# A change to a kernel

A Trainium2 kernel in raw Bass. Each change is traced through the code before it is run; then its result is given, and at the end why.

## The inputs

From the reference program:

~~~python
D_MODEL = 1024
BATCH = 1
SEQ = 512
DEPTH = 1
DEC_BATCH = 1
DEC_SEQ = 32
PAST_LEN = 1024
CHUNK = 64
LEFT_CHUNKS = 8
ATT_WINDOW = LEFT_CHUNKS * CHUNK
A_HEADS = 8
A_HEAD_DIM = 64
A_WIDTH = A_HEADS * A_HEAD_DIM
REL_CLIP = 128
R_HEADS = 4
R_KEY_DIM = 128
R_VAL_DIM = 128
R_WIDTH = R_HEADS * R_VAL_DIM
ROPE_BASE = 10000.0
D_FF = 4 * D_MODEL
NORM_EPS = 1e-6
GN_EPS = 1e-6
IN_SPLITS = (A_WIDTH, A_WIDTH, A_WIDTH, R_HEADS * R_KEY_DIM, R_HEADS * R_KEY_DIM, R_WIDTH, R_WIDTH, D_MODEL, D_MODEL)
IN_COLS = sum(IN_SPLITS)
IN_OFFSETS = tuple(int(o) for o in np.cumsum(IN_SPLITS)[:-1])
kernel_name = 'chunkband_relbias_attn_retention_hybrid_step'
_drawn_inputs = setup_inputs
def setup_inputs(seed: int = 0) -> dict:
    key = jax.random.key(seed)
    ks = jax.random.split(key, 18)
    def nrm(k, shape, scale):
        return scale * jax.random.normal(k, shape, jnp.float32)
    cache_len = min(ATT_WINDOW, PAST_LEN)
    return {
        'x_prompt': nrm(ks[0], (BATCH, SEQ, D_MODEL), 1.0),
        'x_sample': nrm(ks[1], (DEC_BATCH, DEC_SEQ, D_MODEL), 1.0),
        'cache_attn_k': nrm(ks[2], (DEPTH, DEC_BATCH, cache_len, A_HEADS, A_HEAD_DIM), 1.0),
        'cache_attn_v': nrm(ks[3], (DEPTH, DEC_BATCH, cache_len, A_HEADS, A_HEAD_DIM), 1.0),
        'state_retention': nrm(ks[4], (DEPTH, DEC_BATCH, R_HEADS, R_KEY_DIM, R_VAL_DIM), 1.0),
        'norm_mix_pre': 1.0 + nrm(ks[5], (DEPTH, D_MODEL), 0.05),
        'w_in': nrm(ks[6], (DEPTH, D_MODEL, IN_COLS), D_MODEL ** -0.5),
        'rel_bias_table': nrm(ks[7], (DEPTH, A_HEADS, 2 * REL_CLIP + 1), 0.5),
        'w_attn_out': nrm(ks[8], (DEPTH, A_WIDTH, D_MODEL), A_WIDTH ** -0.5),
        'w_ret_out': nrm(ks[9], (DEPTH, R_WIDTH, D_MODEL), R_WIDTH ** -0.5),
        'w_o': nrm(ks[10], (DEPTH, D_MODEL, D_MODEL), D_MODEL ** -0.5),
        'norm_mix_post': 1.0 + nrm(ks[11], (DEPTH, D_MODEL), 0.05),
        'norm_ffn_pre': 1.0 + nrm(ks[12], (DEPTH, D_MODEL), 0.05),
        'w_ff_up': nrm(ks[13], (DEPTH, D_MODEL, D_FF), D_MODEL ** -0.5),
        'w_ff_down': nrm(ks[14], (DEPTH, D_FF, D_MODEL), D_FF ** -0.5),
        'norm_ffn_post': 1.0 + nrm(ks[15], (DEPTH, D_MODEL), 0.05),
    }
def setup_inputs(seed=0):
    import zlib
    import numpy as np
    out = dict(_drawn_inputs(seed))
    spreads = {}
    factors = {}
    for name, (base, spread) in spreads.items():
        noise = np.random.default_rng([zlib.crc32(name.encode()), seed]).standard_normal(out[name].shape)
        drawn = base * np.exp(spread * noise) if base else spread * noise
        out[name] = jnp.asarray(drawn.astype(out[name].dtype))
    for name, factor in factors.items():
        out[name] = (out[name] * factor).astype(out[name].dtype)
    return out
~~~

## The kernel

This version passes the check below. Parts that the changes do not touch are left out, as marked.

~~~python
from contextlib import ExitStack
import concourse.bass as bass
import numpy as np
from concourse import mybir
D = 1024
P = 128
KT = D // P
SEQ, DEC = 512, 32
T = SEQ + DEC
HALF = T // 2
TILES = [(0, P), (P, P), (2 * P, P), (3 * P, P), (SEQ, DEC)]
AH, AD = 8, 64
PAIRS = AH // 2
CACHE = 512
RH, RD = 4, 128
CLIP = 128
TABLE = 2 * CLIP + 1
PAST = 1024
EPS = 1e-6
IN_COLS = 5632
D_FF = 4 * D
STAGE = 2 * P
RC = 136
NEG = -1.0e30
Z_AQ, Z_AK, Z_AV, Z_GATE, Z_SPARE, Z_RQ, Z_RK, Z_RV, Z_RG, Z_SLOTS = 0, 4, 8, 4, 12, 20, 24, 28, 32, 36
# ... lines 26 to 35 left out
    rope = np.zeros((P, 2, T), f)
# ... lines 37 to 51 left out
class Order:
    def __init__(self, eng, sem):
        self.eng, self.sem, self.base, self.n = eng, sem, 0, 0
    def after(self, ins):
        ins.then_inc(self.sem, 1)
        self.n += 1
        self.eng.wait_ge(self.sem, self.base + self.n)
    def flatten(self):
        self.base, self.n = self.base + self.n, 0
    def body(self, i, per):
        self.start = self.base
        self.base, self.n, self.per = self.start + i * per, 0, per
    def leave(self, count):
        assert self.n == self.per, (self.n, self.per)
        self.base, self.n = self.start + count * self.per, 0
def build(nc, a, outs):
    fp, fr = mybir.dt.float32, mybir.dt.float32r
    ALU, ACT, AX = mybir.AluOpType, mybir.ActivationFunctionType, mybir.AxisListType
    ctx = ExitStack()
    with ctx:
        def sem(name):
            return ctx.enter_context(nc.semaphore(name))
        arena_bytes = 212 * 1000
        arena = ctx.enter_context(nc.sbuf_tensor("arena", [P, arena_bytes // 4], fp))
        first = nc.sbuf_base - arena_bytes
        top = [first]
        def place(name, shape, dtype=fp, at=None):
            size = 4 * int(np.prod(shape[1:]))
            size += -size % 32
            where = top[0] if at is None else at
            if at is None:
                top[0] += size
                assert top[0] <= first + arena_bytes, (name, top[0] - first - arena_bytes)
            ends[name] = where + size
            return nc.alloc_sbuf_tensor_at(name, shape, dtype, offset=where)
# ... lines 87 to 100 left out
        rope = place("rope_sb", [P, 2, T])
# ... lines 102 to 119 left out
        bias = place("bias", [P, AH, 2 * P], at=z_at + 4 * T * Z_SPARE)
        kcT = place("kcT", [P, PAIRS, CACHE], at=ends["bias"])
        assert ends["kcT"] <= z_at + 4 * T * Z_RQ
        v_cache = place("v_cache", [P, 4, P])
        q_pad = place("q_pad", [P, 2, T])
# ... lines 125 to 129 left out
        v_nat = place("v_nat", [P, 5, P])
        att_nat = place("att_nat", [P, 5, P])
        neg_max = place("neg_max", [P, 8])
        row_sum = place("row_sum", [P, 8])
        row_inv = place("row_inv", [P, 8])
        att_end = top[0]
        top[0] = work_at
        head_c = place("head_c", [P, RC])
        gate_sig = place("gate_sig", [P, T])
        rq = place("rq", [P, T])
        rk = place("rk", [P, T])
        rv = place("rv", [P, T])
        rope_a = place("rope_a", [P, T])
        rope_b = place("rope_b", [P, T])
        rk_nat = place("rk_nat", [P, 5, P])
        rv_nat = place("rv_nat", [P, 5, P])
        ret_a = place("ret_a", [P, 4 * P + DEC])
        states = place("states", [P, 4, RD])
        state_new = place("state_new", [P, RD])
        ret_o = place("ret_o", [P, 5, RD])
        ret_n = place("ret_n", [P, 5, RD])
        gn_stats = place("gn_stats", [P, 5, 6])
        gn_mv = place("gn_mv", [P, 5, 2])
        gn_std = place("gn_std", [P, 5])
        gn_rstd = place("gn_rstd", [P, 5])
        top[0] = work_at
# ... lines 156 to 162 left out
        acc = [ctx.enter_context(nc.psum_tensor(f"acc{i}", [P, 2, 512], fp)) for i in range(2)]
        wk = ctx.enter_context(nc.psum_tensor("wk", [P, 2048], fp))
        wk_halves = [wk[:, 1024 * i:1024 * i + 1024].rearrange("p (n c) -> p n c", n=2) for i in range(2)]
        table_ext = nc.dram_tensor("table_ext", (AH, 3 * P), fp, kind="Internal").ap()
        ident_in, const_in = sem("ident_in"), sem("const_in")
        x_in = [sem(f"x_in{t}") for t in range(5)]
        w_in_sem = [sem("w_loaded0"), sem("w_loaded1")]
        cache_k_in, table_in, table_filled, table_out, hankel_in = (
            sem("cache_k_in"), sem("table_in"), sem("table_filled"), sem("table_out"), sem("hankel_in"))
        x_tr, x_copied, xg_ready, x_hi, x_lo, x_sum_act, x_sum_dve, var_clear = (
            sem("x_tr"), sem("x_copied"), sem("xg_ready"), sem("x_hi"), sem("x_lo"), sem("x_sum_act"), sem("x_sum_dve"), sem("var_clear"))
        kc_tr, kc_ready, bias_mm, bias_ready = sem("kc_tr"), sem("kc_ready"), sem("bias_mm"), sem("bias_ready")
        sum_mm, var_ready, std_ready, tok_rstd_ready, spread_mm, rstd_ready = (
            sem("sum_mm"), sem("var_ready"), sem("std_ready"), sem("tok_rstd_ready"), sem("spread_mm"), sem("rstd_ready"))
        hi_ready, lo_ready, mm_done, acc_free = sem("hi_ready"), sem("lo_ready"), sem("mm_done"), sem("acc_free")
        dve_order, act_order, pool_order = sem("dve_order"), sem("act_order"), sem("pool_order")
        pair_ready, kv_tr, k_nat_ready, v_nat_ready = sem("pair_ready"), sem("kv_tr"), sem("k_nat_ready"), sem("v_nat_ready")
        scores_mm, max_ready, probs_ready = sem("scores_mm"), sem("max_ready"), sem("probs_ready")
        pT_mm, pT_a, pT_b, pT_c = sem("pT_mm"), sem("pT_a"), sem("pT_b"), sem("pT_c")
        pv_mm, att_nat_ready, att_tr, attT_ready = sem("pv_mm"), sem("att_nat_ready"), sem("att_tr"), sem("attT_ready")
        k_out, v_out, v_cache_in = sem("k_out"), sem("v_out"), sem("v_cache_in")
        ret_const_in, gate_sig_ready, swish_ready, rotated = sem("ret_const_in"), sem("gate_sig_ready"), sem("swish_ready"), sem("rotated")
        ret_ready, rkv_tr, rk_nat_ready, rv_nat_ready = sem("ret_ready"), sem("rkv_tr"), sem("rk_nat_ready"), sem("rv_nat_ready")
        ret_s_mm, ret_a_ready, ret_o_mm, gn_var, gn_root = (
            sem("ret_s_mm"), sem("ret_a_ready"), sem("ret_o_mm"), sem("gn_var"), sem("gn_root"))
        ret_n_ready, ret_tr, retT_ready, state_out = sem("ret_n_ready"), sem("ret_tr"), sem("retT_ready"), sem("state_out")
        in_hi, in_lo, gates_ready, merge_ready, mid_hi_r, mid_lo_r = (
            sem("in_hi"), sem("in_lo"), sem("gates_ready"), sem("merge_ready"), sem("mid_hi_ready"), sem("mid_lo_ready"))
        sq_ready, sq_added = sem("sq_ready"), sem("sq_added")
        scaled_ready, x1_ready, h2_hi, h2_lo = sem("scaled_ready"), sem("x1_ready"), sem("h2_hi"), sem("h2_lo")
        relu2_ready, f_hi, f_lo = sem("relu2_ready"), sem("f_hi"), sem("f_lo")
        outT_ready, out_tr, y_stored, y_zero = sem("outT_ready"), sem("out_tr"), sem("y_stored"), sem("y_zero")
        out_nat = [sem("out_nat_even"), sem("out_nat_odd")]
        block = ctx.enter_context(nc.Block())
        CREDITS = {k_out: 32, v_out: 32, state_out: 32, attT_ready: 1, retT_ready: 1, ret_o_mm: 1, swish_ready: 1, sq_added: 2, f_lo: 2, acc_free: 2}
        G_RET, G_GATE, G_MERGE, G_WO, G_FFN = 3, 7, 11, 13, 15
        def halves(ap):
            return ap.rearrange("p (n c) -> p n c", n=2)
        def evacuated(eng, g, j):
            eng.wait_ge(acc_free, 4 * g + j + 3)
        w_in_v = a["w_in"].rearrange("(k p) n -> p k n", p=P)
        w_ao_v = a["w_attn_out"].rearrange("(k p) n -> p k n", p=P)
        w_ro_v = a["w_ret_out"].rearrange("(k p) n -> p k n", p=P)
        w_o_v = a["w_o"].rearrange("(k p) n -> p k n", p=P)
        w_up_v = a["w_ff_up"].rearrange("(k p) n -> p k n", p=P)
        w_dn_v = a["w_ff_down"].rearrange("(k p) n -> p k n", p=P)
        S_COL = {3: 0, 2: 512, 0: 896, 1: 1024, 4: 1504}
        P_COL = {0: 0, 1: P, 2: 3 * P, 3: 6 * P, 4: 10 * P}
        WIDTH = {0: P, 1: 2 * P, 2: 3 * P, 3: 4 * P, 4: CACHE + DEC}
        NEAR = {0: (0, P), 1: (0, 2 * P), 2: (P, 2 * P), 3: (2 * P, 2 * P), 4: (3 * P, P + DEC)}
        PT_COL = {3: 0, 2: 512, 0: 896, 1: 1024, 4: 1280}
        ORDER = (3, 2, 0, 1, 4)
        def x_psum(t):
            n = TILES[t][1]
            if t in (0, 1):
                return acc[t][:].rearrange("p n (k c) -> p (n k) c", k=4)
            if t in (2, 3):
                return wk[:, 1024 * (t - 2):1024 * (t - 1)].rearrange("p (k c) -> p k c", k=KT)
            return acc[0][:, 0, 0:KT * n].rearrange("p (k c) -> p k c", k=KT)
        def out_psum(m):
            return wk[:, 1024 * (m % 2):1024 * (m % 2) + 5 * P]
        @block.sync
        def _(sp):
# ... lines 226 to 228 left out
            def load(buf, src_a, src_b, col):
                sp.dma_start(w_raw[:, buf, 0:4, :], src_a[:, :, bass.ds(col, STAGE)]).then_inc(w_in_sem[buf], 16)
                sp.dma_start(w_raw[:, buf, 4:8, :], src_b[:, :, bass.ds(col, STAGE)]).then_inc(w_in_sem[buf], 16)
            def load_body(g, src_a, src_b, col):
                for buf in range(2):
                    sp.wait_ge(lo_ready, 4 * g - 2 + 2 * buf)
                    load(buf, src_a, src_b, col + STAGE * buf)
            load(0, w_in_v[:, 0:4], w_in_v[:, 4:8], 0)
            sp.dma_start(k_cache[:], a["cache_attn_k"].rearrange("(t p) c -> p t c", p=P)).then_inc(cache_k_in, 16)
            load(1, w_in_v[:, 0:4], w_in_v[:, 4:8], STAGE)
            sp.dma_start(rope[:], a["rope"]).then_inc(ret_const_in, 16)
            sp.dma_start(decay[:], a["decay"]).then_inc(ret_const_in, 16)
            sp.dma_start(state_in[:], a["state_retention"].rearrange("h d e -> d h e")).then_inc(ret_const_in, 16)
            with sp.Fori(1, G_MERGE) as g:
                load_body(g, w_in_v[:, 0:4], w_in_v[:, 4:8], 512 * g)
# ... lines 244 to 260 left out
        def _(pool):
            order = Order(pool, pool_order)
            pool.dma_start(table_row[:, 0:TABLE], a["rel_bias_table"]).then_inc(table_in, 16)
            pool.wait_ge(table_in, 16)
            pool.tensor_copy(table_row[:, TABLE:3 * P],
                             table_row[:, TABLE - 1:TABLE].to_broadcast([AH, 3 * P - TABLE])).then_inc(table_filled, 1)
            pool.wait_ge(table_filled, 1)
            pool.dma_start(table_ext, table_row[:]).then_inc(table_out, 16)
            pool.wait_ge(table_out, 16)
            pool.dma_start(hankel[:], bass.AP(table_ext.tensor, 1, [[1, P], [3 * P, AH], [1, 2 * P]])).then_inc(hankel_in, 16)
            pool.wait_ge(ret_const_in, 48)
            pool.wait_ge(acc_free, 2 + 4 * G_GATE)
            pool.wait_ge(attT_ready, PAIRS + 1)
            pool.wait_ge(k_out, 32 * PAIRS + 32)
            pool.wait_ge(v_out, 32 * PAIRS + 32)
            def row(slot):
                return z[:, bass.ds(slot, 1), :].rearrange("p a c -> p (a c)")
            def rotary(out, slot):
                order.after(pool.tensor_tensor(rope_a[:], row(slot), rope[:, 0, :], ALU.mult))
                for to, frm in ((0, RD // 2), (RD // 2, 0)):
                    ins = pool.tensor_tensor(rope_b[to:to + RD // 2, :],
                                             z[frm:frm + RD // 2, bass.ds(slot, 1), :].rearrange("p a c -> p (a c)"),
                                             rope[frm:frm + RD // 2, 1, :], ALU.mult)
                    order.after(ins)
                return pool.tensor_tensor(out[:], rope_a[:], rope_b[:], ALU.add)
            with pool.Fori(0, RH) as i:
                order.body(i, 7)
                pool.wait_ge(ret_o_mm, i + 1)
                order.after(rotary(rq, Z_RQ + i))
                rotary(rk, Z_RK + i).then_inc(rotated, 1)
                pool.wait_ge(rotated, i + 1)
                pool.wait_ge(gate_sig_ready, i + 1)
                pool.tensor_tensor(row(Z_RG + i), row(Z_RG + i), gate_sig[:], ALU.mult).then_inc(swish_ready, 1)
            order.leave(RH)
            pool.wait_ge(state_out, 32 * RH + 32)
            def add_squares(norm):
                if norm > 1:
                    pool.wait_ge(sum_mm, norm - 1)
                order.after(pool.memset(sqsum[:], 0.0))
                for m in range(KT):
                    k = KT * (norm - 1) + m
                    pool.wait_ge(sq_ready, k + 1)
                    ins = pool.tensor_tensor(sqsum[:], sqsum[:], sq[:, m % 2, :], ALU.add)
                    ins.then_inc(sq_added, 1)
                    pool.wait_ge(sq_added, k + 3)
            pool.wait_ge(mid_lo_r, KT)
            pool.memset(y_ffn[:], 0.0).then_inc(y_zero, 1)
            add_squares(1)
            pool.wait_ge(sum_mm, 1)
            order.after(pool.memset(sqsum[:], 0.0))
            for m in range(KT):
                pool.wait_ge(scaled_ready, m + 1)
                pool.tensor_tensor(xT[:, m, :], xT[:, m, :], scaled[:, m % 2, :], ALU.add).then_inc(x1_ready, 1)
                pool.wait_ge(sq_ready, KT + m + 1)
                pool.tensor_tensor(sqsum[:], sqsum[:], sq[:, m % 2, :], ALU.add).then_inc(sq_added, 1)
                pool.wait_ge(sq_added, KT + m + 3)
            add_squares(3)
            for m in range(KT):
                pool.wait_ge(scaled_ready, KT + m + 1)
                pool.tensor_tensor(y_ffn[:, m, :], xT[:, m, :], scaled[:, m % 2, :], ALU.add).then_inc(outT_ready, 1)
        @block.scalar
        def _(act):
            order = Order(act, act_order)
            def split_hi(u, v, wait_load=None):
                if wait_load is not None:
                    act.wait_ge(w_in_sem[v // 2], wait_load)
                act.activation(w_hi[:, v % 2], w_raw[:, v // 2, :, P * (v % 2):P * (v % 2) + P], ACT.Copy).then_inc(hi_ready, 1)
            def split_ahead(g, j):
                act.wait_ge(mm_done, 4 * g + j + 1)
                v = (j + 2) % 4
                split_hi(4 * g + j + 2, v, {0: 32 * (g + 1), 2: 32 * (g + 2)}.get(j))
# ... lines 332 to 350 left out
            def root(norm):
                act.wait_ge(var_ready, norm + 1)
                act.activation(tok_rstd[:, 0:5], tok_var[:, 0:5], ACT.Sqrt).then_inc(std_ready, 1)
            root(0)
            act.wait_ge(kc_tr, 1)
            act.activation(kcT[:], wk[:].rearrange("p (a b) -> p a b", a=PAIRS), ACT.Copy).then_inc(kc_ready, 1)
            with act.Fori(0, G_RET) as g:
                for j in range(4):
                    split_ahead(g, j)
            def exps(i, e):
                for k, t in enumerate(ORDER):
                    n = TILES[t][1]
                    if k in (0, 1, 3):
                        act.wait_ge(max_ready, 6 * i + 3 * e + (1, 2, 2, 3, 3)[k])
                    act.activation(probs[0:n, P_COL[t]:P_COL[t] + WIDTH[t]], wk[0:n, S_COL[t]:S_COL[t] + WIDTH[t]],
                                   ACT.Exp, bias=neg_max[0:n, t:t + 1], accum_out=row_sum[0:n, t:t + 1]).then_inc(probs_ready, 1)
            def probsT_copy(i, e):
                act.wait_ge(pT_mm, 6 * i + 3 * e + 2)
                act.activation(probsT[:, 512:1024], wk[:, 512:1024], ACT.Copy).then_inc(pT_b, 1)
            def store_kv(i):
                for nat, ready, stored, name in ((k_nat, k_nat_ready, k_out, "new_k"), (v_nat, v_nat_ready, v_out, "new_v")):
                    act.wait_ge(ready, i + 1)
                    act.dma_start(outs[name + "_prompt"].rearrange("(t p) c -> p t c", p=P)[:, :, bass.ds(P * i, P)],
                                  nat[:, 0:4, :]).then_inc(stored, 16)
                    act.dma_start(outs[name + "_sample"][:, bass.ds(P * i, P)], nat[0:DEC, 4, :]).then_inc(stored, 16)
            with act.Fori(0, PAIRS) as i:
                g = i + G_RET
                act.wait_ge(attT_ready, i + 1)
                act.dma_start(v_cache[:], a["cache_attn_v"].rearrange("(t p) c -> p t c", p=P)[:, :, bass.ds(P * i, P)])\
                    .then_inc(v_cache_in, 16)
                split_ahead(g, 0)
                act.wait_ge(kv_tr, i + 1)
                act.wait_ge(v_out, 32 * i + 32)
                act.activation(v_nat[:, 0:4, :], wk[:, 1024:1536].rearrange("p (t c) -> p t c", t=4), ACT.Copy)
                act.activation(v_nat[0:DEC, 4, :], wk[0:DEC, 1536:1664], ACT.Copy).then_inc(v_nat_ready, 1)
                split_ahead(g, 1)
                store_kv(i)
                exps(i, 0)
                probsT_copy(i, 0)
                split_ahead(g, 2)
                exps(i, 1)
                probsT_copy(i, 1)
                split_ahead(g, 3)
            act.wait_ge(attT_ready, PAIRS + 1)
            act.wait_ge(k_out, 32 * PAIRS + 32)
            act.wait_ge(v_out, 32 * PAIRS + 32)
            with act.Fori(0, RH) as i:
                g = i + G_GATE
                act.wait_ge(swish_ready, i + 1)
                split_ahead(g, 0)
                act.activation(gate_sig[:], z[:, bass.ds(Z_RG + i, 1), :].rearrange("p a c -> p (a c)"), ACT.Sigmoid)\
                    .then_inc(gate_sig_ready, 1)
                act.wait_ge(rkv_tr, i + 1)
                act.activation(rv_nat[:, 0:4, :], wk[:, 1024:1536].rearrange("p (t c) -> p t c", t=4), ACT.Copy)
                act.activation(rv_nat[0:DEC, 4, :], wk[0:DEC, 1536:1664], ACT.Copy).then_inc(rv_nat_ready, 1)
                split_ahead(g, 1)
                act.wait_ge(ret_a_ready, i + 1)
                act.dma_start(outs["new_state_prompt"][bass.ds(i, 1)].rearrange("h d e -> (h d) e"), states[:, 3, :]).then_inc(state_out, 16)
                act.dma_start(outs["new_state_sample"][bass.ds(i, 1)].rearrange("h d e -> (h d) e"), state_new[:]).then_inc(state_out, 16)
                split_ahead(g, 2)
                act.wait_ge(gn_var, i + 1)
                act.activation(gn_std[:, 0:4], gn_std[:, 0:4], ACT.Sqrt)
                act.activation(gn_std[0:DEC, 4:5], gn_std[0:DEC, 4:5], ACT.Sqrt).then_inc(gn_root, 1)
                split_ahead(g, 3)
            act.wait_ge(mm_done, 4 * G_MERGE)
            for k in range(KT):
                if k == 4:
                    act.wait_ge(retT_ready, RH + 1)
                if k == 0:
                    act.wait_ge(attT_ready, PAIRS + 1)
                act.activation(act_hi[:, k, :], z[:, k if k < 4 else Z_RQ + k - 4, :], ACT.Copy).then_inc(in_hi, 1)
            act.wait_ge(acc_free, 2 + 4 * G_MERGE)
            with act.Fori(0, 2) as i:
                for j in range(4):
# ... lines 425 to 431 left out
            with act.Fori(0, 2) as i:
                for j in range(4):
                    split_ahead(i + G_WO, j)
                    evacuated(act, i + G_WO, j)
                    act.wait_ge(sq_added, 4 * i + j + 1)
                    act.activation(sq[:, j % 2, :], y_mix[:, 4 * i + j, :], ACT.Square).then_inc(sq_ready, 1)
            root(1)
            for m in range(KT):
                act.wait_ge(x1_ready, m + 1)
                act.activation(act_hi[:, m, :], xT[:, m, :], ACT.Copy, scale=gains[:, 2, m:m + 1]).then_inc(h2_hi, 1)
                act.wait_ge(sq_added, KT + m + 1)
                act.activation(sq[:, m % 2, :], xT[:, m, :], ACT.Square).then_inc(sq_ready, 1)
            root(2)
            def up(c, i):
                for j in range(4):
                    g = G_FFN + 4 * c + i
                    split_ahead(g, j)
                    k = 8 * c + 4 * i + j
                    evacuated(act, g, j)
                    act.wait_ge(f_lo, k + 1)
                    ins = act.activation(relu2[:, j % 2, :], relu[:, j % 2, :], ACT.Square)
                    ins.then_inc(relu2_ready, 1)
                    act.wait_ge(relu2_ready, k + 1)
                    act.activation(mid_hi[:, 4 * i + j, :], relu2[:, j % 2, :], ACT.Copy).then_inc(f_hi, 1)
# ... lines 456 to 463 left out
            for m in range(KT):
                if m < KT - 2:
                    split_ahead(G_FFN + 14 + m // 4, m % 4)
                evacuated(act, G_FFN + 14 + m // 4, m % 4)
                act.wait_ge(sq_added, 2 * KT + m + 1)
                act.activation(sq[:, m % 2, :], y_ffn[:, m, :], ACT.Square).then_inc(sq_ready, 1)
            root(3)
# ... lines 471 to 475 left out
        def _(pe):
            def column_tile(g, j, hi, lo, kt=range(KT), dst=None, first_=True, last=True, before=None):
                dst = acc[j % 2] if dst is None else dst
                if first_:
                    pe.wait_ge(lo_ready, 4 * g + j + 1)
                    pe.wait_ge(acc_free, 4 * g + j + 1)
                ks = list(kt)
                for k in ks:
                    if before:
                        before(k)
                    for n in range(2):
                        cols = slice(HALF * n, HALF * n + HALF)
                        pe.matmul(dst[:, n, 0:HALF], w_hi[:, j % 2, k, :], hi[:, k, cols], start=(k == ks[0]), stop=False)
                    for n in range(2):
                        cols = slice(HALF * n, HALF * n + HALF)
                        pe.matmul(dst[:, n, 0:HALF], w_hi[:, j % 2, k, :], lo[:, k, cols], start=False, stop=False)
                    for n in range(2):
                        cols = slice(HALF * n, HALF * n + HALF)
                        ins = pe.matmul(dst[:, n, 0:HALF], w_lo[:, j % 2, k, :], hi[:, k, cols], start=False, stop=(k == ks[-1]))
                if last:
                    ins.then_inc(mm_done, 1)
            def tr(out, in_):
                n = in_.shape[0]
                return pe.transpose(out, in_, ident[0:n, 0:n])
# ... lines 500 to 514 left out
            def feature_sum(norm):
                for t, (s, n) in enumerate(TILES):
                    ins = pe.matmul(wk[0:n, 1024 + t:1025 + t], sqsum[:, s:s + n], ones[:, 0:1], start=True, stop=True)
                ins.then_inc(sum_mm, 1)
            def spread(norm):
                pe.wait_ge(tok_rstd_ready, norm + 1)
                for t, (s, n) in enumerate(TILES):
                    ins = pe.matmul(wk[:, s:s + n], tok_rstd[0:n, t:t + 1].to_broadcast([n, P]), ident[0:n, 0:n], start=True, stop=True)
                ins.then_inc(spread_mm, 1)
# ... lines 524 to 538 left out
            def scores(i, e):
                for t in ORDER:
                    s, n = TILES[t]
                    q = q_pad[:, e, s:s + n]
                    if t < 4:
                        ins = pe.matmul(wk[:, S_COL[t]:S_COL[t] + WIDTH[t]], q, k_pair[:, 0:WIDTH[t]], start=True, stop=True)
                    else:
                        pe.matmul(wk[0:n, 1504:1536], q, kcT[:, bass.ds(i, 1), 0:32].rearrange("p a c -> p (a c)"), start=True, stop=True)
                        pe.matmul(wk[0:n, 1536:2016], q, kcT[:, bass.ds(i, 1), 32:CACHE].rearrange("p a c -> p (a c)"), start=True, stop=True)
                        ins = pe.matmul(wk[0:n, 2016:2048], q, k_pair[:, SEQ:T], start=True, stop=True)
                ins.then_inc(scores_mm, 1)
# ... lines 550 to 575 left out
            def to_natural(src, col):
                for t, (s, n) in enumerate(TILES):
                    ins = tr(wk[0:n, col + P * t:col + P * t + P], src[:, s:s + n])
                return ins
            with pe.Fori(0, PAIRS) as i:
# ... lines 581 to 583 left out
                pe.wait_ge(bias_ready, 1)
                pe.wait_ge(attT_ready, i + 1)
                to_natural(k_pair, 0)
                to_natural(v_pair, 1024).then_inc(kv_tr, 1)
# ... lines 588 to 594 left out
                pe.wait_ge(att_nat_ready, 2 * i + 1)
                scores(i, 1)
                column_tile(g, 3, act_hi, act_lo)
                probs_times_v(i, 1)
                pe.wait_ge(att_nat_ready, 2 * i + 2)
                for t, (s, n) in enumerate(TILES):
                    ins = tr(wk[:, s:s + n], att_nat[0:n, t, :])
                ins.then_inc(att_tr, 1)
            with pe.Fori(0, RH) as i:
                g = i + G_GATE
                column_tile(g, 0, act_hi, act_lo)
                pe.wait_ge(ret_ready, i + 1)
                pe.wait_ge(rotated, i + 1)
                pe.wait_ge(retT_ready, i + 1)
                pe.wait_ge(attT_ready, PAIRS + 1)
                to_natural(rk, 0)
                to_natural(rv, 1024).then_inc(rkv_tr, 1)
                column_tile(g, 1, act_hi, act_lo)
                pe.wait_ge(rk_nat_ready, i + 1)
                pe.wait_ge(rv_nat_ready, i + 1)
                for t, (s, n) in enumerate(TILES):
                    pe.matmul(wk[0:n, s:s + n], rk[:, s:s + n], rq[:, s:s + n], start=True, stop=True)
                for t, (s, n) in enumerate(TILES):
                    ins = pe.matmul(wk[:, 1024 + RD * t:1024 + RD * t + RD], rk_nat[0:n, t, :], rv_nat[0:n, t, :], start=True, stop=True)
                ins.then_inc(ret_s_mm, 1)
                column_tile(g, 2, act_hi, act_lo)
                pe.wait_ge(ret_a_ready, i + 1)
                for t, (s, n) in enumerate(TILES):
                    out = wk[0:n, RD * t:RD * t + RD]
                    alone = t == 0
                    ins = pe.matmul(out, ret_a[0:n, s:s + n], rv_nat[0:n, t, :], start=True, stop=alone)
                    if t == 4:
                        ins = pe.matmul(out, rq[:, s:s + n], state_in[:, bass.ds(i, 1), :].rearrange("p a c -> p (a c)"), start=False, stop=True)
                    elif t:
                        ins = pe.matmul(out, rq[:, s:s + n], states[:, t - 1, :], start=False, stop=True)
                ins.then_inc(ret_o_mm, 1)
                column_tile(g, 3, act_hi, act_lo)
                pe.wait_ge(ret_n_ready, i + 1)
                for t, (s, n) in enumerate(TILES):
                    ins = tr(wk[:, 1024 + s:1024 + s + n], ret_n[0:n, t, :])
                ins.then_inc(ret_tr, 1)
            pe.wait_ge(retT_ready, RH + 1)
            with pe.Fori(0, 2) as i:
                for j in range(4):
                    def branch_ready(k):
                        pe.wait_ge(in_lo, k + 1)
                    column_tile(i + G_MERGE, j, act_hi, act_lo, range(4), last=False, before=branch_ready)
                    column_tile(i + G_MERGE, j, act_hi, act_lo, range(4, 8), dst=wk_halves[j % 2], first_=False, before=branch_ready)
            with pe.Fori(0, 2) as i:
                for j in range(4):
                    def merge_split(k):
                        pe.wait_ge(mid_lo_r, k + 1)
                    column_tile(i + G_WO, j, mid_hi, mid_lo, before=merge_split if j == 0 else None)
            pe.wait_ge(sq_added, KT + 2)
            feature_sum(1)
            spread(1)
            pe.wait_ge(sq_added, 2 * KT + 2)
            feature_sum(2)
            spread(2)
            def ffn(c, last):
                def h2_split(k):
                    pe.wait_ge(h2_lo, k + 1)
                with pe.Fori(0, 2) as i:
                    for j in range(4):
                        column_tile(G_FFN + 4 * c + i, j, act_hi, act_lo, before=h2_split if j == 0 else None)
                def hidden_split(k):
                    pe.wait_ge(f_lo, 8 * c + k + 3)
                with pe.Fori(0, 2) as i:
                    for j in range(4):
                        column_tile(G_FFN + 2 + 4 * c + i, j, mid_hi, mid_lo, before=hidden_split if j == 0 else None)
            with pe.Fori(0, 3) as c:
                ffn(c, False)
            ffn(3, True)
            pe.wait_ge(sq_added, 3 * KT + 2)
            feature_sum(3)
            spread(3)
# ... lines 671 to 680 left out
        def _(dve):
            order = Order(dve, dve_order)
            def copy(out, in_):
                return dve.tensor_scalar(out, in_, 1.0, None, ALU.mult)
            def split_lo(u, v):
                dve.wait_ge(hi_ready, u + 1)
                dve.tensor_tensor(w_lo[:, v % 2], w_raw[:, v // 2, :, P * (v % 2):P * (v % 2) + P],
                                  w_hi[:, v % 2].bitcast(fp), ALU.subtract).then_inc(lo_ready, 1)
            def split_ahead(g, j):
                split_lo(4 * g + j + 2, (j + 2) % 4)
            def to_z(g, j, slot):
                dve.wait_ge(mm_done, 4 * g + j + 1)
                dve.tensor_tensor(z[:, bass.ds(slot, 1), :].rearrange("p a (n c) -> p (a n) c", n=2),
                                  acc[j % 2][:, :, 0:HALF], halves(rstd[:]), ALU.mult).then_inc(acc_free, 1)
            dve.memset(tok_var[:], 1.0).then_inc(var_clear, 1)
            dve.memset(q_pad[:], 0.0)
            dve.wait_ge(const_in, 48)
            dve.wait_ge(var_clear, 1)
            for t, (s, n) in enumerate(TILES):
# ... lines 700 to 704 left out
                dve.tensor_tensor(xg[:, t % 2, :, 0:n], xT[:, :, s:s + n],
                                  gains[:, 0, :].unsqueeze(2).to_broadcast([P, KT, n]), ALU.mult).then_inc(xg_ready, 1)
                dve.wait_ge(x_hi, t + 1)
                dve.tensor_tensor(act_lo[:, :, s:s + n], xg[:, t % 2, :, 0:n], act_hi[:, :, s:s + n].bitcast(fp), ALU.subtract)\
# ... lines 709 to 712 left out
            def norm(n):
                if n:
                    dve.wait_ge(sum_mm, n)
                    dve.tensor_scalar(tok_var[:, 0:4], wk[:, 1024:1028], 1.0 / D, EPS, ALU.mult, ALU.add)
                    dve.tensor_scalar(tok_var[0:DEC, 4:5], wk[0:DEC, 1028:1029], 1.0 / D, EPS, ALU.mult, ALU.add).then_inc(var_ready, 1)
                else:
                    dve.wait_ge(x_sum_act, 2)
                    dve.wait_ge(x_sum_dve, 3)
                    dve.tensor_scalar(tok_var[:, 0:5], tok_var[:, 0:5], 1.0 / D, EPS, ALU.mult, ALU.add).then_inc(var_ready, 1)
                dve.wait_ge(std_ready, n + 1)
                dve.reciprocal(tok_rstd[:, 0:5], tok_rstd[:, 0:5]).then_inc(tok_rstd_ready, 1)
# ... lines 724 to 752 left out
            def probsT_copies(i, e):
                dve.wait_ge(pT_mm, 6 * i + 3 * e + 1)
                dve.tensor_copy(probsT[:, 0:512], wk[:, 0:512]).then_inc(pT_a, 1)
                dve.wait_ge(pT_mm, 6 * i + 3 * e + 3)
                dve.tensor_copy(probsT[:, 1024:1408], wk[:, 1024:1408])
                dve.tensor_copy(probsT[0:DEC, 1408:1440], wk[0:DEC, 1408:1440]).then_inc(pT_c, 1)
            def att_to_natural(i, e):
                dve.wait_ge(probs_ready, 10 * i + 5 * e + 5)
                dve.reciprocal(row_inv[:, 0:4], row_sum[:, 0:4])
                order.after(dve.reciprocal(row_inv[0:DEC, 4:5], row_sum[0:DEC, 4:5]))
                dve.wait_ge(pv_mm, 2 * i + e + 1)
                dve.tensor_tensor(att_nat[:, 0:4, AD * e:AD * e + AD], wk[:, 1536:1792].rearrange("p (t c) -> p t c", t=4),
                                  row_inv[:, 0:4].unsqueeze(2).to_broadcast([P, 4, AD]), ALU.mult)
                dve.tensor_scalar(att_nat[0:DEC, 4, AD * e:AD * e + AD], wk[0:DEC, 1792:1856], row_inv[0:DEC, 4:5], None, ALU.mult)\
                    .then_inc(att_nat_ready, 1)
            with dve.Fori(0, PAIRS) as i:
# ... lines 769 to 773 left out
                copy(k_pair[:], z[:, bass.ds(Z_AK + i, 1), :].rearrange("p a c -> p (a c)"))
                copy(v_pair[:], z[:, bass.ds(Z_AV + i, 1), :].rearrange("p a c -> p (a c)")).then_inc(pair_ready, 1)
                to_z(g, 0, Z_RQ + 4 * i)
                split_ahead(g, 0)
                dve.wait_ge(kv_tr, i + 1)
                dve.wait_ge(k_out, 32 * i + 32)
                dve.tensor_copy(k_nat[:, 0:4, :], wk[:, 0:512].rearrange("p (t c) -> p t c", t=4))
                dve.tensor_copy(k_nat[0:DEC, 4, :], wk[0:DEC, 512:640]).then_inc(k_nat_ready, 1)
                to_z(g, 1, Z_RQ + 4 * i + 1)
                split_ahead(g, 1)
                masked_max(i, 0)
                probsT_copies(i, 0)
                att_to_natural(i, 0)
                to_z(g, 2, Z_RQ + 4 * i + 2)
                split_ahead(g, 2)
                masked_max(i, 1)
                probsT_copies(i, 1)
                att_to_natural(i, 1)
                dve.wait_ge(att_tr, i + 1)
                copy(z[:, bass.ds(i, 1), :].rearrange("p a c -> p (a c)"), wk[:, 0:T]).then_inc(attT_ready, 1)
                to_z(g, 3, Z_RQ + 4 * i + 3)
                split_ahead(g, 3)
            order.leave(PAIRS)
            with dve.Fori(0, RH) as i:
                g = i + G_GATE
                order.body(i, 8)
                copy(head_c[:], decay[:, bass.ds(i, 1), :].rearrange("p a c -> p (a c)"))
                copy(rv[:], z[:, bass.ds(Z_RV + i, 1), :].rearrange("p a c -> p (a c)")).then_inc(ret_ready, 1)
                to_z(g, 0, Z_GATE + 4 * i)
                split_ahead(g, 0)
                dve.wait_ge(rkv_tr, i + 1)
                dve.tensor_scalar(rk_nat[:, 0:4, :], wk[:, 0:512].rearrange("p (t c) -> p t c", t=4), head_c[:, P + 1:P + 2], None, ALU.mult)
                dve.tensor_scalar(rk_nat[0:DEC, 4, :], wk[0:DEC, 512:640], head_c[0:DEC, P + 2:P + 3], None, ALU.mult).then_inc(rk_nat_ready, 1)
                to_z(g, 1, Z_GATE + 4 * i + 1)
                split_ahead(g, 1)
                dve.wait_ge(ret_s_mm, i + 1)
                dve.wait_ge(state_out, 32 * i + 32)
                dve.tensor_tensor(ret_a[:, 0:SEQ].rearrange("p (t c) -> p t c", t=4), wk[:, 0:SEQ].rearrange("p (t c) -> p t c", t=4),
                                  head_c[:, 0:P].unsqueeze(1).to_broadcast([P, 4, P]), ALU.mult)
                dve.tensor_tensor(ret_a[0:DEC, SEQ:T], wk[0:DEC, SEQ:T], head_c[0:DEC, 0:DEC], ALU.mult)
                order.after(dve.tensor_copy(states[:, 0, :], wk[:, 1024:1024 + RD]))
                for t in range(1, 4):
                    order.after(dve.scalar_tensor_tensor(states[:, t, :], states[:, t - 1, :], head_c[:, P + 3:P + 4],
                                                         wk[:, 1024 + RD * t:1024 + RD * t + RD], ALU.mult, ALU.add))
                dve.scalar_tensor_tensor(state_new[:], state_in[:, bass.ds(i, 1), :].rearrange("p a c -> p (a c)"), head_c[:, P + 4:P + 5],
                                         wk[:, 1536:1536 + RD], ALU.mult, ALU.add).then_inc(ret_a_ready, 1)
                to_z(g, 2, Z_GATE + 4 * i + 2)
                dve.wait_ge(ret_o_mm, i + 2)
                dve.tensor_scalar(ret_o[:, 0:4, :], wk[:, 0:SEQ].rearrange("p (t c) -> p t c", t=4), head_c[:, P:P + 1], None, ALU.mult)
                order.after(dve.tensor_scalar(ret_o[0:DEC, 4, :], wk[0:DEC, SEQ:SEQ + RD], head_c[0:DEC, P:P + 1], None, ALU.mult))
                for t, (s, n) in enumerate(TILES):
                    ins = dve.bn_stats(gn_stats[0:n, t, :], ret_o[0:n, t, :])
                order.after(ins)
                split_ahead(g, 2)
                for t, (s, n) in enumerate(TILES):
                    ins = dve.bn_aggr(gn_mv[0:n, t, :], gn_stats[0:n, t, :])
                order.after(ins)
                dve.tensor_scalar(gn_std[:, 0:4], gn_mv[:, 0:4, 1], EPS, None, ALU.add)
                dve.tensor_scalar(gn_std[0:DEC, 4:5], gn_mv[0:DEC, 4, 1:2], EPS, None, ALU.add).then_inc(gn_var, 1)
                dve.wait_ge(gn_root, i + 1)
                dve.reciprocal(gn_rstd[:, 0:4], gn_std[:, 0:4])
                order.after(dve.reciprocal(gn_rstd[0:DEC, 4:5], gn_std[0:DEC, 4:5]))
                for t, (s, n) in enumerate(TILES):
                    ins = dve.tensor_scalar(ret_n[0:n, t, :], ret_o[0:n, t, :], gn_mv[0:n, t, 0:1], gn_rstd[0:n, t:t + 1],
                                            ALU.subtract, ALU.mult)
                ins.then_inc(ret_n_ready, 1)
                to_z(g, 3, Z_GATE + 4 * i + 3)
                split_ahead(g, 3)
                dve.wait_ge(ret_tr, i + 1)
                dve.wait_ge(swish_ready, i + 2)
                dve.tensor_tensor(z[:, bass.ds(Z_RQ + i, 1), :].rearrange("p a c -> p (a c)"), wk[:, 1024:1024 + T],
                                  z[:, bass.ds(Z_RG + i, 1), :].rearrange("p a c -> p (a c)"), ALU.mult).then_inc(retT_ready, 1)
            order.leave(RH)
            for k in range(KT):
                dve.wait_ge(in_hi, k + 1)
                dve.tensor_tensor(act_lo[:, k, :], z[:, k if k < 4 else Z_RQ + k - 4, :], act_hi[:, k, :].bitcast(fp), ALU.subtract)\
                    .then_inc(in_lo, 1)
            with dve.Fori(0, 2) as i:
                for j in range(4):
                    m = 4 * i + j
                    dve.wait_ge(gates_ready, m + 1)
                    dve.wait_ge(mm_done, 4 * G_MERGE + m + 1)
                    dve.tensor_tensor(halves(part_a[:]), acc[j % 2][:, :, 0:HALF],
                                      z[:, bass.ds(Z_GATE + m, 1), :].rearrange("p a (n c) -> p (a n) c", n=2), ALU.mult)
                    ins = dve.tensor_tensor(halves(part_b[:]), wk_halves[j % 2][:, :, 0:HALF],
                                            z[:, bass.ds(Z_GATE + KT + m, 1), :].rearrange("p a (n c) -> p (a n) c", n=2), ALU.mult)
                    ins.then_inc(acc_free, 1)
                    evacuated(dve, i + G_MERGE, j)
                    dve.tensor_tensor(merged[:, j % 2, :], part_a[:], part_b[:], ALU.add).then_inc(merge_ready, 1)
                    split_ahead(i + G_MERGE, j)
                    dve.wait_ge(mid_hi_r, m + 1)
                    dve.tensor_tensor(mid_lo[:, bass.ds(m, 1), :].rearrange("p a c -> p (a c)"), merged[:, j % 2, :],
                                      mid_hi[:, bass.ds(m, 1), :].rearrange("p a c -> p (a c)").bitcast(fp), ALU.subtract).then_inc(mid_lo_r, 1)
            with dve.Fori(0, 2) as i:
                for j in range(4):
                    dve.wait_ge(mm_done, 4 * (i + G_WO) + j + 1)
                    copy(y_mix[:, bass.ds(4 * i + j, 1), :].rearrange("p a (n c) -> p (a n) c", n=2),
                                    acc[j % 2][:, :, 0:HALF]).then_inc(acc_free, 1)
                    split_ahead(i + G_WO, j)
            norm(1)
            def h2_low(m):
                dve.wait_ge(h2_hi, m + 1)
                dve.scalar_tensor_tensor(act_lo[:, m, :], xT[:, m, :], gains[:, 2, m:m + 1], act_hi[:, m, :].bitcast(fp),
                                         ALU.mult, ALU.subtract).then_inc(h2_lo, 1)
            for m in range(KT):
                if m >= 2:
# ... lines 880 to 886 left out
            def up(c, i):
                for j in range(4):
                    g = G_FFN + 4 * c + i
                    k = 8 * c + 4 * i + j
                    dve.wait_ge(mm_done, 4 * g + j + 1)
                    dve.scalar_tensor_tensor(halves(relu[:, j % 2, :]), acc[j % 2][:, :, 0:HALF], 0.0, halves(rstd[:]),
                                             ALU.max, ALU.mult).then_inc(acc_free, 1)
                    split_ahead(g, j)
                    dve.wait_ge(f_hi, k + 1)
                    dve.tensor_tensor(mid_lo[:, bass.ds(4 * i + j, 1), :].rearrange("p a c -> p (a c)"), relu2[:, j % 2, :],
                                      mid_hi[:, bass.ds(4 * i + j, 1), :].rearrange("p a c -> p (a c)").bitcast(fp), ALU.subtract).then_inc(f_lo, 1)
            def down_tile(g, j, m, ahead=True):
                dve.wait_ge(mm_done, 4 * g + j + 1)
                y = y_ffn[:, bass.ds(m, 1), :].rearrange("p a (n c) -> p (a n) c", n=2)
                dve.tensor_tensor(y, y, acc[j % 2][:, :, 0:HALF], ALU.add).then_inc(acc_free, 1)
                if ahead:
                    split_ahead(g, j)
# ... lines 904 to 915 left out
            def natural(m):
                dve.wait_ge(out_tr, m + 1)
                dve.tensor_copy(y_out[:, 0:4, P * m:P * m + P], out_psum(m)[:, 0:SEQ].rearrange("p (t c) -> p t c", t=4))
                dve.tensor_copy(y_out[0:DEC, 4, P * m:P * m + P], out_psum(m)[0:DEC, SEQ:5 * P]).then_inc(out_nat[0], 1)
# ... lines 920 to 927 left out
_INS = ['x_prompt', 'x_sample', 'cache_attn_k', 'cache_attn_v', 'state_retention', 'w_in', 'rel_bias_table',
        'w_attn_out', 'w_ret_out', 'w_o', 'w_ff_up', 'w_ff_down']
_GAINS = ['norm_mix_pre', 'norm_mix_post', 'norm_ffn_pre', 'norm_ffn_post']
_OUTS = [("y_prompt", (1, SEQ, D)), ("y_sample", (1, DEC, D)), ("new_k_prompt", (SEQ, AH * AD)), ("new_v_prompt", (SEQ, AH * AD)),
         ("new_state_prompt", (RH, RD, RD)), ("new_k_sample", (DEC, AH * AD)), ("new_v_sample", (DEC, AH * AD)),
         ("new_state_sample", (RH, RD, RD))]
def kernel(**inputs):
# ... lines 935 to 949 left out
    args = {n: nc.dram_tensor("in_" + n, a.shape, mybir.dt.from_np(a.dtype), kind="ExternalInput").ap() for n, a in arrays.items()}
    outs = {n: nc.dram_tensor("out_" + n, s, mybir.dt.float32, kind="ExternalOutput").ap() for n, s in _OUTS}
# ... lines 952 to 958 left out
~~~

## The check

Each version is built for the chip and then run in the instruction-level simulator with its race detector on. The run must end, and the outputs must be finite and agree with the reference within bounds. A version can fail by a data race, a semaphore race, a deadlock, NaN or inf, wrong values, a read of memory that it has not written, or a refusal by the build. The simulator fills memory that was never written with NaN and refuses most reads of bytes that still belong to an earlier tile.

## Change 1, to the kernel above

~~~diff
--- before.py
+++ after.py
@@ -139,8 +139,9 @@
         rq = place("rq", [P, T])
         rk = place("rk", [P, T])
         rv = place("rv", [P, T])
-        rope_a = place("rope_a", [P, T])
-        rope_b = place("rope_b", [P, T])
+        rope_q = place("rope_q", [P, T])
+        rope_k = place("rope_k", [P, T])
+        gate_row = place("gate_row", [P, T])
         rk_nat = place("rk_nat", [P, 5, P])
         rv_nat = place("rv_nat", [P, 5, P])
         ret_a = place("ret_a", [P, 4 * P + DEC])
@@ -181,7 +182,8 @@
         pT_mm, pT_a, pT_b, pT_c = sem("pT_mm"), sem("pT_a"), sem("pT_b"), sem("pT_c")
         pv_mm, att_nat_ready, att_tr, attT_ready = sem("pv_mm"), sem("att_nat_ready"), sem("att_tr"), sem("attT_ready")
         k_out, v_out, v_cache_in = sem("k_out"), sem("v_out"), sem("v_cache_in")
-        ret_const_in, gate_sig_ready, swish_ready, rotated = sem("ret_const_in"), sem("gate_sig_ready"), sem("swish_ready"), sem("rotated")
+        ret_const_in, gate_sig_ready, swish_ready, q_rotated = sem("ret_const_in"), sem("gate_sig_ready"), sem("swish_ready"), sem("q_rotated")
+        q_copied, gate_copied = sem("q_copied"), sem("gate_copied")
         ret_ready, rkv_tr, rk_nat_ready, rv_nat_ready = sem("ret_ready"), sem("rkv_tr"), sem("rk_nat_ready"), sem("rv_nat_ready")
         ret_s_mm, ret_a_ready, ret_o_mm, gn_var, gn_root = (
             sem("ret_s_mm"), sem("ret_a_ready"), sem("ret_o_mm"), sem("gn_var"), sem("gn_root"))
@@ -194,7 +196,7 @@
         outT_ready, out_tr, y_stored, y_zero = sem("outT_ready"), sem("out_tr"), sem("y_stored"), sem("y_zero")
         out_nat = [sem("out_nat_even"), sem("out_nat_odd")]
         block = ctx.enter_context(nc.Block())
-        CREDITS = {k_out: 32, v_out: 32, state_out: 32, attT_ready: 1, retT_ready: 1, ret_o_mm: 1, swish_ready: 1, sq_added: 2, f_lo: 2, acc_free: 2}
+        CREDITS = {k_out: 32, v_out: 32, state_out: 32, attT_ready: 1, retT_ready: 1, sq_added: 2, f_lo: 2, acc_free: 2}
         G_RET, G_GATE, G_MERGE, G_WO, G_FFN = 3, 7, 11, 13, 15
         def halves(ap):
             return ap.rearrange("p (n c) -> p n c", n=2)
@@ -273,24 +275,15 @@
             pool.wait_ge(attT_ready, PAIRS + 1)
             pool.wait_ge(k_out, 32 * PAIRS + 32)
             pool.wait_ge(v_out, 32 * PAIRS + 32)
-            def row(slot):
-                return z[:, bass.ds(slot, 1), :].rearrange("p a c -> p (a c)")
-            def rotary(out, slot):
-                order.after(pool.tensor_tensor(rope_a[:], row(slot), rope[:, 0, :], ALU.mult))
+            with pool.Fori(0, RH) as i:
+                order.body(i, 3)
+                pool.wait_ge(q_copied, i + 1)
                 for to, frm in ((0, RD // 2), (RD // 2, 0)):
-                    ins = pool.tensor_tensor(rope_b[to:to + RD // 2, :],
-                                             z[frm:frm + RD // 2, bass.ds(slot, 1), :].rearrange("p a c -> p (a c)"),
-                                             rope[frm:frm + RD // 2, 1, :], ALU.mult)
-                    order.after(ins)
-                return pool.tensor_tensor(out[:], rope_a[:], rope_b[:], ALU.add)
-            with pool.Fori(0, RH) as i:
-                order.body(i, 7)
-                pool.wait_ge(ret_o_mm, i + 1)
-                order.after(rotary(rq, Z_RQ + i))
-                rotary(rk, Z_RK + i).then_inc(rotated, 1)
-                pool.wait_ge(rotated, i + 1)
+                    order.after(pool.tensor_tensor(rope_q[to:to + RD // 2, :], rq[frm:frm + RD // 2, :], rope[frm:frm + RD // 2, 1, :], ALU.mult))
+                order.after(pool.tensor_tensor(rq[:], rq[:], rope[:, 0, :], ALU.mult))
+                pool.tensor_tensor(rq[:], rq[:], rope_q[:], ALU.add).then_inc(q_rotated, 1)
                 pool.wait_ge(gate_sig_ready, i + 1)
-                pool.tensor_tensor(row(Z_RG + i), row(Z_RG + i), gate_sig[:], ALU.mult).then_inc(swish_ready, 1)
+                pool.tensor_tensor(gate_row[:], gate_row[:], gate_sig[:], ALU.mult).then_inc(swish_ready, 1)
             order.leave(RH)
             pool.wait_ge(state_out, 32 * RH + 32)
             def add_squares(norm):
@@ -391,15 +384,11 @@
                 exps(i, 1)
                 probsT_copy(i, 1)
                 split_ahead(g, 3)
-            act.wait_ge(attT_ready, PAIRS + 1)
-            act.wait_ge(k_out, 32 * PAIRS + 32)
-            act.wait_ge(v_out, 32 * PAIRS + 32)
             with act.Fori(0, RH) as i:
                 g = i + G_GATE
-                act.wait_ge(swish_ready, i + 1)
                 split_ahead(g, 0)
-                act.activation(gate_sig[:], z[:, bass.ds(Z_RG + i, 1), :].rearrange("p a c -> p (a c)"), ACT.Sigmoid)\
-                    .then_inc(gate_sig_ready, 1)
+                act.wait_ge(gate_copied, i + 1)
+                act.activation(gate_sig[:], gate_row[:], ACT.Sigmoid).then_inc(gate_sig_ready, 1)
                 act.wait_ge(rkv_tr, i + 1)
                 act.activation(rv_nat[:, 0:4, :], wk[:, 1024:1536].rearrange("p (t c) -> p t c", t=4), ACT.Copy)
                 act.activation(rv_nat[0:DEC, 4, :], wk[0:DEC, 1536:1664], ACT.Copy).then_inc(rv_nat_ready, 1)
@@ -604,12 +593,12 @@
                 g = i + G_GATE
                 column_tile(g, 0, act_hi, act_lo)
                 pe.wait_ge(ret_ready, i + 1)
-                pe.wait_ge(rotated, i + 1)
                 pe.wait_ge(retT_ready, i + 1)
                 pe.wait_ge(attT_ready, PAIRS + 1)
                 to_natural(rk, 0)
                 to_natural(rv, 1024).then_inc(rkv_tr, 1)
                 column_tile(g, 1, act_hi, act_lo)
+                pe.wait_ge(q_rotated, i + 1)
                 pe.wait_ge(rk_nat_ready, i + 1)
                 pe.wait_ge(rv_nat_ready, i + 1)
                 for t, (s, n) in enumerate(TILES):
@@ -794,11 +783,22 @@
                 to_z(g, 3, Z_RQ + 4 * i + 3)
                 split_ahead(g, 3)
             order.leave(PAIRS)
+            dve.wait_ge(ret_const_in, 48)
+            dve.wait_ge(k_out, 32 * PAIRS + 32)
+            dve.wait_ge(v_out, 32 * PAIRS + 32)
             with dve.Fori(0, RH) as i:
                 g = i + G_GATE
-                order.body(i, 8)
+                order.body(i, 9)
+                def row(slot, frm=0, to=P):
+                    return z[frm:to, bass.ds(slot, 1), :].rearrange("p a c -> p (a c)")
+                copy(rq[:], row(Z_RQ + i)).then_inc(q_copied, 1)
                 copy(head_c[:], decay[:, bass.ds(i, 1), :].rearrange("p a c -> p (a c)"))
-                copy(rv[:], z[:, bass.ds(Z_RV + i, 1), :].rearrange("p a c -> p (a c)")).then_inc(ret_ready, 1)
+                for to, frm in ((0, RD // 2), (RD // 2, 0)):
+                    dve.tensor_tensor(rope_k[to:to + RD // 2, :], row(Z_RK + i, frm, frm + RD // 2), rope[frm:frm + RD // 2, 1, :], ALU.mult)
+                order.after(dve.tensor_tensor(rk[:], row(Z_RK + i), rope[:, 0, :], ALU.mult))
+                dve.tensor_tensor(rk[:], rk[:], rope_k[:], ALU.add)
+                copy(rv[:], row(Z_RV + i)).then_inc(ret_ready, 1)
+                copy(gate_row[:], row(Z_RG + i)).then_inc(gate_copied, 1)
                 to_z(g, 0, Z_GATE + 4 * i)
                 split_ahead(g, 0)
                 dve.wait_ge(rkv_tr, i + 1)
@@ -818,7 +818,7 @@
                 dve.scalar_tensor_tensor(state_new[:], state_in[:, bass.ds(i, 1), :].rearrange("p a c -> p (a c)"), head_c[:, P + 4:P + 5],
                                          wk[:, 1536:1536 + RD], ALU.mult, ALU.add).then_inc(ret_a_ready, 1)
                 to_z(g, 2, Z_GATE + 4 * i + 2)
-                dve.wait_ge(ret_o_mm, i + 2)
+                dve.wait_ge(ret_o_mm, i + 1)
                 dve.tensor_scalar(ret_o[:, 0:4, :], wk[:, 0:SEQ].rearrange("p (t c) -> p t c", t=4), head_c[:, P:P + 1], None, ALU.mult)
                 order.after(dve.tensor_scalar(ret_o[0:DEC, 4, :], wk[0:DEC, SEQ:SEQ + RD], head_c[0:DEC, P:P + 1], None, ALU.mult))
                 for t, (s, n) in enumerate(TILES):
@@ -840,9 +840,9 @@
                 to_z(g, 3, Z_GATE + 4 * i + 3)
                 split_ahead(g, 3)
                 dve.wait_ge(ret_tr, i + 1)
-                dve.wait_ge(swish_ready, i + 2)
+                dve.wait_ge(swish_ready, i + 1)
                 dve.tensor_tensor(z[:, bass.ds(Z_RQ + i, 1), :].rearrange("p a c -> p (a c)"), wk[:, 1024:1024 + T],
-                                  z[:, bass.ds(Z_RG + i, 1), :].rearrange("p a c -> p (a c)"), ALU.mult).then_inc(retT_ready, 1)
+                                  gate_row[:], ALU.mult).then_inc(retT_ready, 1)
             order.leave(RH)
             for k in range(KT):
                 dve.wait_ge(in_hi, k + 1)
~~~

### Trace

**Step 1. Hunks in order.**
- Placement: `rope_a`, `rope_b` go; `rope_q`, `rope_k`, `gate_row` come, one `[P, T]` row (2176 bytes) more; `rk_nat` and later retention buffers shift up.
- Semaphores: `rotated` becomes `q_rotated`; `q_copied`, `gate_copied` are new.
- `CREDITS`: `ret_o_mm` and `swish_ready` leave.
- Pool loop: rotates q only, in place in `rq`; multiplies `gate_row` by `gate_sig`; 3 ordered instructions per trip.
- ACT: three waits before the loop and the `swish_ready` wait go; sigmoid reads `gate_row` after `gate_copied`.
- PE: the `rotated` wait becomes `q_rotated`, moved before the S matmuls.
- DVE: three waits before the loop; copies to `rq` and `gate_row`, k rotation; `order.body(i, 9)`.
- DVE: `ret_o_mm` wait i+2 becomes i+1; `swish_ready` i+2 becomes i+1; the final product reads `gate_row`.

**Step 2. Counts of the order semaphores.** Does 9 match? On DVE: the `rk` product 1, `states` copy 2, three state steps 5, `ret_o` 6, `bn_stats` 7, `bn_aggr` 8, reciprocal 9. On Pool: two halves and one in-place product, 3. Both meet `assert self.n == self.per`.

**Step 3. Credits.** `ret_o_mm` starts without its extra 1. PE increments it once per trip, so trip 0 gives 1, trip 2 gives 3, trip 3 gives 4; DVE waits 1, 3, 4. The same holds for `swish_ready`. The printed waits that used the credit, Pool's `ret_o_mm, i + 1` and ACT's `swish_ready, i + 1`, are gone. `retT_ready` keeps its credit, and PE still waits i+1. The lines that apply the credits are left out.

**Step 4. k rotation on DVE.** Are the operands legal? `row(Z_RK + i, frm, frm + RD // 2)` and `rope[frm:...]` both start at partition 0, or both at 64. The Trainium skill's VectorE page warns of two SBUF inputs starting in different quadrants; here they agree, and in `rk + rope_k` both start at 0. Outputs may start elsewhere: nothing in that rule concerns the output alone, beyond holding an instruction back.

Is `rope_k` landed before the add? Only the third instruction is ordered: `order.after(dve.tensor_tensor(rk[:], ...))`. The two half products precede it on the same strict FIFO engine, and the VectorE page says a held next operation starts only once the pipeline has emptied, while a semaphore or one intervening operation removes a stale read. The later product's completion is waited on, so the halves are behind a completed later instruction. The add then reads finished `rk` and `rope_k`. `rope_k` has 64 + 64 partitions written, so nothing is unwritten. The sign and half selection match the old `rotary`. The step closes.

**Step 5. Handover of `rk` and `rv` to PE.** The add has no increment; `copy(rv[:], ...)` follows it and carries `ret_ready`. DVE is FIFO, so the later completion covers the add. PE waits `ret_ready, i + 1` before `to_natural(rk, 0)`. Overwriting in the next trip: PE's last read of `rk` is before `ret_s_mm`, of `rv` before `rkv_tr`; DVE waits for both within the trip.

**Step 6. `rq` across DVE, Pool, PE.** DVE writes it and increments `q_copied`; Pool waits i+1. Pool's cross products read `rq[frm:...]`; could the in-place product overwrite `rq` while another Q7 core still reads? The GPSIMD page says consecutive Pool instructions are no barrier. Each `order.after` waits on Pool's own semaphore, including the second half and the product, so the add sees finished `rq` and `rope_q`. PE waits `q_rotated, i + 1` before its first use of `rq`. Trip i+1's copy: PE's last read, `rq[:, s:s + n]` in the output group, is under `ret_o_mm`, which DVE awaited at i+1; that chain also covers Pool's read of `rope_q`. It closes on `dve.wait_ge(ret_o_mm, i + 1)`.

**Step 7. `gate_row` and `gate_sig`.** DVE copy, `gate_copied`, ACT sigmoid, `gate_sig_ready`, Pool in-place product, `swish_ready`, DVE final product. Each arrow has a wait at i+1. Trip i+1: does ACT overwrite `gate_sig` under Pool? ACT needs `gate_copied` i+2, which DVE gives only after `swish_ready` i+1. Does DVE overwrite `gate_row` early? Its own final read precedes, and the copy sits behind the new trip's `order.after`. Both close.

**Step 8. Source rows in `z`.** Pool's guard `acc_free, 2 + 4 * G_GATE` no longer stands between `to_z` and the readers on DVE. Slots 20, 24, 28, 32 are read at trip 0. Slot 32 was written by `to_z(g, 0, ...)` of pair 3, followed by `order.after` in `att_to_natural`. Slot 35, the last written, is read at trip 3 only. Slot Z_RQ+i is overwritten at the end of trip i, after its copy. Gate tiles go to slots 4 to 19, none of them read here.

**Step 9. Reuse of the attention space.** ACT lost three waits; is its first retention write, `gate_sig`, still safe? `gate_copied` 1 follows DVE's waits for `k_out` and `v_out` at 160, and DVE's `att_tr` wait at PAIRS, by which PE's attention reads are done (PE completes matmuls in order). ACT's `split_ahead(g, 0)` before it touches only `w_hi` and `w_raw`. DVE's earliest write, `rq`, also comes after those waits. `rope` and `decay` are behind `ret_const_in, 48`, the full total of three DMAs, so no partial count passes.

Do the shifted `states` meet a later buffer during their DMA? `states` moves from 20896 to 23072 bytes past `work_at`. The later placements are left out; nothing printed shows a collision. Growth is 2176 bytes and the total cannot be formed.

**Step 10. Deadlock at trip 0 and later.** DVE's preamble waits on ACT stores issued in the pair loop. Then `rq`, `ret_ready` and `gate_copied` come without needing PE. PE finishes tile 0, transposes, finishes tile 1, waits `q_rotated`; Pool needs only `q_copied` for that. ACT reaches the sigmoid after tile 0's `mm_done`; Pool then releases `swish_ready`. DVE waits for it only after tile 3. PE at trip 1 waits `retT_ready` 2, given by trip 0's end. No cycle appears; trip 3 is the same.

**Step 11. PSUM.** `to_natural` into `wk` still waits for `attT_ready` 5 and `retT_ready`, so DVE's previous `wk` reads are over. `ret_o` is read only after the real output group of that trip: value i+1 without a credit.

**Step 12. Weighing.** No fault was found. The riskiest access is DVE's copy into `rq` over PE's and Pool's previous trip, closed by `dve.wait_ge(ret_o_mm, i + 1)`. The remaining doubt is the unseen layout after the shift. The forecast is a pass.

Verdict before the run: it passes the check (chance of passing: 88 in 100).

### Result

The version passed the check.

## Why change 1 passed

A near version failed with a data race:

~~~text
RaceCondition: Single-core race (core 0)
READ(head_c_92) without proper synchronization with prior op WRITE(head_c_92) which is DVE instruction #249, but this READ is only synchronized with DVE instructions through #248.
Prior Instruction I-4184 : DVE TensorScalarPtr out=[dt.float32@head_c_92_set:[[136, 128], [1, 136]]] in=[dt.float32@decay_sb_63_set:R[DVE_tmp_4189][[544, 128], [1, 136]], 1] op0=AluOpType.mult reverse0=False op1=AluOpType.bypass reverse1=False apply_transpose=False is_tensor_scalar_addr=False is_scalar_tensor_tensor=False is_tensor_tensor_scan=False negate_second_output=False 
[cut]
~~~

From that version to this one:

~~~diff
--- before.py
+++ after.py
@@ -793,4 +793,5 @@
                     return z[frm:to, bass.ds(slot, 1), :].rearrange("p a c -> p (a c)")
                 copy(rq[:], row(Z_RQ + i)).then_inc(q_copied, 1)
+                copy(head_c[:], decay[:, bass.ds(i, 1), :].rearrange("p a c -> p (a c)"))
                 for to, frm in ((0, RD // 2), (RD // 2, 0)):
                     dve.tensor_tensor(rope_k[to:to + RD // 2, :], row(Z_RK + i, frm, frm + RD // 2), rope[frm:frm + RD // 2, 1, :], ALU.mult)
@@ -798,5 +799,4 @@
                 dve.tensor_tensor(rk[:], rk[:], rope_k[:], ALU.add)
                 copy(rv[:], row(Z_RV + i)).then_inc(ret_ready, 1)
-                copy(head_c[:], decay[:, bass.ds(i, 1), :].rearrange("p a c -> p (a c)"))
                 copy(gate_row[:], row(Z_RG + i)).then_inc(gate_copied, 1)
                 to_z(g, 0, Z_GATE + 4 * i)
~~~

The easiest place to break is `head_c`. DVE copies it each trip from `decay`, and DVE later uses columns of it as pointer scalars, first in the `rk_nat` product with `head_c[:, P + 1:P + 2]`. No increment sits on that copy, so a later instruction that DVE waits for, directly or through another engine, must cover it.

Here the copy stands before `order.after(dve.tensor_tensor(rk[:], row(Z_RK + i), rope[:, 0, :], ALU.mult))`, which DVE itself waits for. It also stands before `copy(rv[:], ...).then_inc(ret_ready, 1)`, which PE waits for before giving `rkv_tr`, and DVE waits for `rkv_tr` before the product. The kernel before the change had that second cover.

The near version put the copy after the `ret_ready` line. Its message says the WRITE is DVE instruction #249 and the READ is synchronized only through #248. By the order of the lines, #248 is likely the `rv` copy and the READ likely DVE's `rk_nat` product; the cut message names neither. The following `gate_copied` does not help: ACT's `split_ahead(g, 0)` precedes its sigmoid, so the `hi_ready` that DVE awaits there says nothing of it.

The deciding rule, from the message, is that a read needs a wait or an explicit drain covering its writer, on the same engine too. On the chip (not run), the Trainium skill's VectorE page reports that one intervening operation removed the stale read, and the near version has several.

The trace in hindsight. The forecast was right, but no step traced `head_c`; the trace named the `rq` copy as riskiest. Step 2 counted the `order.after` that covers `head_c` without connecting the two, and step 5 used the `ret_ready` handover only for `rk` and `rv`.

Step 10 is incomplete in "Pool needs only `q_copied` for that". At trip 0 Pool must first pass its preamble, with `acc_free` at 2 + 28 = 30 and `attT_ready` at 5 among its waits; at later trips it must also finish the previous trip's `gate_sig_ready` wait and product. DVE gives or awaits each of these before that trip's `q_copied`, so the step's conclusion of no cycle holds.

Step 3 rested on left-out lines that apply `CREDITS`, and step 9 on left-out placements after the 2176-byte shift. The run shows neither fails the check.

To carry over. When DVE lines are reordered around an increment, check for each buffer copied without its own increment that before the first read the reading engine itself still waits, directly or through another engine that waited, for a DVE compute instruction or drain after the copy, or, where DVE itself is the reader, drains, pointer-scalar reads on the same engine included.
